# A change to a kernel

A Trainium2 kernel in raw Bass. Each change is traced through the code before it is run; then its result is given, and at the end why.

## The inputs

From the reference program:

~~~python
D_MODEL = 1024
BATCH = 1
SEQ = 256
DEPTH = 2
CHUNK = 64
EPS = 1e-6
ROPE_BASE = 10000.0
RET_HEADS = 4
RET_DIM = 128
RET_VDIM = 128
ATT_HEADS = 8
ATT_DIM = 64
ATT_LEFT_CHUNKS = 8
REL_CLIP = 128
REL_SIZE = CHUNK - 1 + REL_CLIP + 1
SB_HEADS = 16
SB_DIM = 64
SB_BLOCK = 128
N_EXPERTS = 16
N_GROUPS = 4
TOP_K = 2
D_EXPERT = 512
N_EVEN = (DEPTH + 1) // 2
N_ODD = DEPTH // 2
RET_W = RET_HEADS * RET_DIM
RET_VW = RET_HEADS * RET_VDIM
ATT_W = ATT_HEADS * ATT_DIM
EVEN_IN = 2 * RET_W + 2 * RET_VW + 3 * ATT_W
EVEN_MIX = RET_VW + ATT_W
EVEN_SPLITS = (RET_W, 2 * RET_W, 2 * RET_W + RET_VW, 2 * RET_W + 2 * RET_VW,
               2 * RET_W + 2 * RET_VW + ATT_W, 2 * RET_W + 2 * RET_VW + 2 * ATT_W)
SB_W = SB_HEADS * SB_DIM
ODD_IN = 3 * SB_W
HEAD_DIM = 64
N_A_LAYERS = DEPTH // 2
N_B_LAYERS = DEPTH - N_A_LAYERS
MEM_LEN = 256
MEM_HEADS = 4
MEM_W = MEM_HEADS * HEAD_DIM
RWKV_HEADS = (D_MODEL - MEM_W) // HEAD_DIM
RWKV_W = RWKV_HEADS * HEAD_DIM
BLOCK = 128
def setup_inputs(seed=0):
    out = dict(first_inputs(seed))
    for name, value in second_inputs(seed + 1).items():
        if name != "x":
            out[name + "_2"] = value
    return out
def setup_inputs(seed=0):
    import zlib
    import numpy as np
    out = dict(_drawn_inputs(seed))
    spreads = {}
    factors = {'att_q_norm_g': 8.0,
     'att_k_norm_g': 3.64,
     'ffn_pre_norm_2': 4.765,
     'mix_norm_2': 3.517,
     'ffn_post_norm_2': 5.769,
     'mem_norm_2': 8.0,
     'mem_q_norm_2': 8.0,
     'mem_k_norm_2': 8.0,
     'a_w_up_2': 5.368,
     'a_a0_2': 3.176,
     'a_kk_scale_2': 64.0,
     'a_k_a_2': 6.016,
     'a_lnx_g_2': 52.633,
     'a_lnx_b_2': 64.0,
     'b_q_norm_2': 8.0,
     'kv_norm_2': 22.355,
     'kv_k_norm_2': 21.697,
     'rel_bias_2': 17.36}
    for name, (base, spread) in spreads.items():
        noise = np.random.default_rng([zlib.crc32(name.encode()), seed]).standard_normal(out[name].shape)
        drawn = base * np.exp(spread * noise) if base else spread * noise
        out[name] = __import__('jax').numpy.asarray(drawn.astype(out[name].dtype))
    for name, factor in factors.items():
        out[name] = (out[name] * factor).astype(out[name].dtype)
    return out
~~~

## The kernel

This version passes the check below. Parts that the changes do not touch are left out, as marked.

~~~python
from contextlib import ExitStack
import math
import numpy as np
import concourse.bass as bass
from concourse import mybir
F32 = mybir.dt.float32
F32R = mybir.dt.float32r
BF16 = mybir.dt.bfloat16
U32 = mybir.dt.uint32
I32 = mybir.dt.int32
ALU = mybir.AluOpType
ACT = mybir.ActivationFunctionType
AX = mybir.AxisListType
P = 128
T = 256
NT = T // P
# ... lines 17 to 23 left out
CHUNK = 64
# ... lines 25 to 222 left out
SHIFTED = ["n_even", "n_moe0", "n_odd", "n_moe1"]
# ... lines 224 to 229 left out
HT, XN, PROJ, ROWS, WORK = 0, 2048, 4096, 11264, 15360
# ... lines 231 to 236 left out
NORM_OF = {"n_moe0": "even_out", "n_odd": "moe0", "n_moe1": "odd_out", "n_pre0": "moe1", "n_mix0": "pre0",
           "n_post0": "a_out", "n_kv": "post0", "n_mix1": "pre1", "n_post1": "b_out"}
STREAMED = list(NORM_OF)
def squares(nm):
    if nm not in STREAMED:
        return [(t, 0, D, 0, None) for t in range(NT)]
    src = NORM_OF[nm]
# ... lines 244 to 259 left out
def build(nc, a, out):
    ctx = ExitStack()
    with ctx:
        def sb(name, shape, dt=F32):
            return ctx.enter_context(nc.sbuf_tensor(name, shape, dt))
        sems = {}
        def sem(name):
            if name not in sems:
                sems[name] = ctx.enter_context(nc.semaphore(name))
            return sems[name]
        scratch_bias = nc.dram_tensor("bias_rows", [20, 512], F32, kind="Internal").ap()
# ... lines 271 to 292 left out
        psum = ctx.enter_context(nc.psum_tensor("psum", [P, 8, 512], F32))
        def bank(b, n=1):
            return psum[:, b, :] if n == 1 else psum[:, b:b + n, :].rearrange("p b n -> p (b n)")
        def view(off, *dims):
            n = int(np.prod(dims))
            v = pool[:, off:off + n]
            if len(dims) == 2:
                return v.rearrange("p (a b) -> p a b", a=dims[0])
            if len(dims) == 3:
                return v.rearrange("p (a b c) -> p a b c", a=dims[0], b=dims[1])
            return v
        off = 0
        K = {}
# ... lines 306 to 308 left out
        ident = K["ident"]
# ... lines 310 to 410 left out
        slots_a, slots_b = view(HT, KD, T), view(PROJ + ADA_W, KD, P)
# ... lines 412 to 425 left out
        q_mem_a = view(PROJ + 5120, NT, 256)
        F = view(PROJ, SHIFT_TILES, T)
        sh_tmp = [view(PROJ + 5632 + 260 * i, 260) for i in range(4)]
        W = [view(WORK + 1536 * i, 6, T) for i in range(6)]
        Wf = [view(WORK + 1536 * i, 1536) for i in range(6)]
        Fr, Fk, Fv = F[:, 0:6, :], F[:, 6:12, :], F[:, 12:18, :]
        rw_reset = view(XN + D, T)
        rk_cols = view(HT + 1536, 6, 2)
        ka_rest = view(HT + 1548, 6)
        q_mem_t = view(PROJ + 5632, 2, T)
        mem_p = [view(XN, 2, T), view(XN + 1280, 2, T)]
        mem_pt = [view(PROJ + 6144 + 512 * i, 512) for i in range(2)]
        e_up, e_down = view(ROWS, 1536), view(ROWS + 1536, 6, T)
        key_norm = W[5][0:12, 0, :]
        head_spread = view(ROWS, 768)[0:12]
        v_tok, b_tok, k_tok = (view(WORK + 1536 * i, NT, 768) for i in range(3))
        TT = pool[:, ROWS:ROWS + 1536].rearrange("p (i m n) -> p i m n", i=6, m=4)
# ... lines 443 to 452 stand in the diff
        out_m = [
            pool[:, WORK + 4608 + 512 * r:WORK + 5120 + 512 * r].rearrange("p (e w t n) -> p e w t n", e=2, w=2, t=NT)
            for r in range(2)]
        state = pool[:, WORK + 7680:WORK + 8832].rearrange("p (c i n) -> p c i n", c=3, i=6)
        y_r = xn[:, :, 0:768]
        yc = view(WORK + 4608, NT, 768)
        y_add = rwkv_par[:, 0:1536].rearrange("p (t n) -> p t n", t=NT)
        kd_t = view(PROJ, 6, T)
        v_d = view(PROJ + 1536, NT, 768)
        kd = view(WORK, NT, 768)
        q_d = view(PROJ + 3072, NT, D)
        qd_t = view(PROJ + 5120, 8, T)
# ... lines 465 to 467 left out
        def job(kind, h, t):
            half = slice(64 * (h % 2), 64 * (h % 2) + 64)
            halves = [slice(64 * e, 64 * e + 64) for e in range(2)]
            qs, n = slice(P * t, P * t + P), P * (t + 1)
# ... lines 472 to 551 left out
        def _(sp):
# ... lines 553 to 562 left out
            def load(n, src, k):
                s = PL.pieces[n]["slot"]
                sp.dma_start(piece(n).rearrange("p (k n) -> p k n", k=k), src).then_inc(sem(f"landed{s}"), 16)
            def static_piece(n):
# ... lines 567 to 571 left out
                if kind == "ada":
                    src = a["ada_w"][0].rearrange("(p t) n -> p (t n)", t=KD)
                    load(n, src[:, what * PIECE:(what + 1) * PIECE].unsqueeze(1), 1)
                elif kind == "gemm":
                    name, o, cols, k0, ks = what
                    src = {"even_in": a["even_w_in"][0], "even_out": a["even_w_out"][0], "odd_in": a["odd_w_in"][0],
# ... lines 578 to 580 left out
                elif kind == "rwkv":
                    for m, (o, src) in enumerate((
# ... lines 583 to 586 left out
                        sp.dma_start(rows[:, o:o + src.shape[1]], src).then_inc(sem("rwkv_in"), 16)
# ... lines 588 to 590 left out
            def moe(name):
# ... lines 592 to 594 left out
                for n in range(m["first"], m["first"] + 6 * NE):
# ... lines 596 to 602 left out
                    if kind in ("pgate", "pup", "pdown"):
                        w = a[{"pgate": "exp_w_gate", "pup": "exp_w_up", "pdown": "exp_w_down"}[kind]]
                        dst = piece(n).rearrange("p (k e n) -> p k e n", k=2, e=2)
                        for e in range(2):
                            src = w[layer, 4 * group[3] + 2 * c + e]
                            if kind == "pdown":
                                src = src[P * half:P * half + P, :].rearrange("p (h n) -> p h n", h=2)
                            else:
                                src = src.rearrange("(k p) n -> p k n", p=P)[:, 2 * half:2 * half + 2, :]
                            sp.dma_start(dst[:, :, e, :], src).then_inc(sem(f"landed{pc['slot']}"), 16)
# ... lines 613 to 632 left out
        def _(pl):
            pl.dma_start(cact[:, :], a["c"].rearrange("a (p t) -> p (a t)", t=KD)).then_inc(sem("c_in"), 16)
            def mem_weights(layer, half):
                src = a["mem_w_kv_2"][layer].rearrange("(k p) n -> p k n", p=P)[:, 4 * half:4 * half + 4, :]
                pl.dma_start(mem_w[layer][half], src).then_inc(sem("mem_w1" if layer else f"mem_w0{half}"), 16)
# ... lines 638 to 666 left out
            def toeplitz(dst, row, t):
                n = P * (t + 1)
                src = bass.AP(tensor=scratch_bias.tensor, offset=row * 512 + 128 - P * t, ap=[[1, P], [1, n]])
# ... lines 670 to 744 left out
        def flat(v):
            return v if len(v.shape) == 2 else v.rearrange("p a b -> p (a b)")
# ... lines 747 to 781 left out
        def _(pe):
            def transposes(nm, *ready):
                for r in ready:
                    pe.wait_ge(sem(r[0]), r[1])
                for i, (srcs, _) in enumerate(TRS[nm]):
                    B = TR_BASE[nm] + i
# ... lines 788 to 836 left out
            def gemm(nm, beside=None):
# ... lines 838 to 846 left out
                for c in range(g["n"]):
# ... lines 848 to 854 left out
                    for lo, cols, k0, ks in g["parts"][c]:
# ... lines 856 to 858 left out
                        if kind in ("feat", "shift"):
                            for f in range(2):
                                fs, dst = slice(P * f, P * f + P), bank(pair + lo // 256)[:, T * f:T * f + T]
# ... lines 862 to 867 left out
                        else:
                            for t in range(NT):
                                ts, dst = slice(P * t, P * t + P), bank(pair + t)[:, lo:lo + cols]
# ... lines 871 to 1436 left out
            for i in range(6):
                m = pe.matmul(bank(6)[0:12, 0:T], K["head_slide"][:, 10 - 2 * i:22 - 2 * i], W[4][:, i, :], start=i == 0,
# ... lines 1439 to 1468 left out
            for t in range(NT):
                for i in range(6):
                    m = pe.matmul(bank(0)[:, 12 * t + 2 * i:12 * t + 2 * i + 2], W[4][:, i, P * t:P * t + P],
                                  rk_cols[:, i, :], start=True, stop=True)
            m.then_inc(sem("rw_bonus_ps"), 1)
            transposes("rw_b", ("rw_scaled", 2))
            transposes("rw_k", ("rw_scaled", 3))
            pe.wait_ge(sem("rw_scaled"), 4)
            transposed("rw_k")
            halves = [slice(64 * e, 64 * e + 64) for e in range(2)]
# ... lines 1479 to 1570 stand in the diff
                new = (b, half) not in begun
                begun.add((b, half))
                return new
            for i in range(7):
                if i < 6:
                    if i > 0:
                        pe.wait_ge(sem("rw_bk"), i)
                    for w, left in enumerate((W[5], Fk)):
                        for t in range(NT):
                            for q in range(2):
                                tk, o = slice(P * t + 64 * q, P * t + 64 * q + 64), P * w + 64 * t
                                for e in range(2):
                                    m = pe.matmul(bank(4 + e)[halves[q], o:o + 64], left[halves[e], i, tk],
                                                  Fr[halves[e], i, tk], start=True, stop=True)
                                    m_last[e] = m
                    for m in m_last:
# ... lines 1587 to 1589 left out
                    for m4 in range(4):
                        t, o = m4 % 2, 128 * i + 64 * (m4 // 2)
                        for w, right in enumerate((kk_tok, U)):
                            for hq in halves:
                                m = pe.matmul(bank(3)[hq, P * m4 + 64 * w:P * m4 + 64 * w + 64], TT[hq, i, m4, :],
                                              right[hq, t, o:o + 64], start=True, stop=True)
                                m_last[hq.start // 64] = m
                    for m in m_last:
                        m.then_inc(sem("rw_gh_ps"), 1)
                if i >= 1:
# ... lines 1600 to 1607 left out
                    for t in range(NT):
                        for e, q in quarters:
                            m_last[q] = pe.matmul(bank(6 + q)[halves[e], 256 + 64 * t:320 + 64 * t], neg_g[r][halves[q], t, halves[e]],
                                                  out_m[r][halves[q], e, 0, t, :], start=first(6 + q, e), stop=True,
                                                  skip_group_check=True)
                        ahead = [(e, q, slice(P * j + 64 * e, P * j + 64 * e + 64)) for e, q in quarters if 2 * t + q < 3]
                        for e, q, cols in ahead:
                            pe.matmul(bank(6 + q)[halves[e], 64 * t:64 * t + 64], neg_g[r][halves[q], t, halves[e]],
                                      b_tok[halves[q], t, cols], start=False, stop=True, skip_group_check=True)
# ... lines 1617 to 1661 left out
            m_last[0].then_inc(sem("pe_rows"), 1)
# ... lines 1663 to 1665 left out
            m_last[0].then_inc(sem("rw_y_ps"), 1)
# ... lines 1667 to 1707 left out
        def _(act):
# ... lines 1709 to 1719 left out
            def mem_moved(l):
# ... lines 1721 to 1723 left out
                act.activation(mem_keys_tok[:, l], ps[:, :, 0:256], ACT.Copy).then_inc(sem("mem_moved"), 1)
# ... lines 1725 to 1788 left out
            def gemm(nm, last=None, first=None, after=None):
# ... lines 1790 to 1793 left out
                for c in range(g["n"]):
                    G = g["base"] + c
                    kind, dst = gemm_dst(nm, c)
# ... lines 1797 to 1818 left out
                    if kind == "copy":
                        d = dst[:, 0, :]
                        act.activation(d, ps[:, 0:d.shape[1]], ACT.Copy).then_inc(sem("ev_act"), 1)
# ... lines 1822 to 1828 left out
                    elif kind == "shift":
                        for f in range(4):
# ... lines 1831 to 1834 left out
                            act.activation(tmp[:, 1:T + 1], bank(2 * (G % 4) + f // 2)[:, T * (f % 2):T * (f % 2) + T],
                                           ACT.Copy, scale=rcols[:, n:n + 1]).then_inc(sem("shift_mu"), 1)
                    if 2 * c + 4 < count:
                        split_piece(nm, 2 * c + 4, 2 * c + 4)
            def transposes(nm):
                for i, (srcs, dst) in enumerate(TRS[nm]):
                    B = TR_BASE[nm] + i
                    if B % 2 == 0:
                        act.wait_ge(sem("tr_done"), B + 1)
                        src = bank(4 + B % 4)[:, 0:P * len(srcs)]
                        act.activation(dst, src if len(dst.shape) == 2 else src.rearrange("p (t n) -> p t n", t=NT),
                                       ACT.Copy).then_inc(sem("tr_act"), 1)
            def even_turned(nm, some):
                for i in some:
                    B = TR_BASE[nm] + i
# ... lines 1850 to 1852 left out
            def heads_squares(n, parts):
                for dst, v in zip(SQUARED[n], parts):
                    act.activation(dst, v, ACT.Square).then_inc(sem("heads_sq"), 1)
# ... lines 1856 to 1866 left out
            def mix_split(nm, blocks):
                for i in blocks:
                    b, at = MIX[nm][i]
                    act.wait_ge(sem("mix_ps"), MIX_BASE[nm] + i + 1)
                    act.activation(flat(h_hi[:, 2 * b:2 * b + 2, :]), bank(at), ACT.Copy).then_inc(sem("h_split_hi"), 1)
            def swiglu(nm, beside=None):
# ... lines 1873 to 1877 left out
                def low(kind, c, out_):
                    b = 4 if kind == "gate" else 6
                    act.wait_ge(sem("w_used"), U0 + FFN_AT[kind, c] + 1)
                    act.activation(out_, psum[:, b:b + 2, T:2 * T], ACT.Copy).then_inc(sem("low_moved"), 1)
                split(2)
                for c in range(FFN_CHUNKS):
# ... lines 1884 to 1888 left out
                    act.activation(flat(hid[c % 2]), flat(hid[c % 2]), ACT.Silu).then_inc(sem("silu_done"), 1)
# ... lines 1890 to 1894 left out
            def attention(kind, beside=None):
                jobs, base = JOBS[kind], JOB_BASE[kind]
                probs, probs_t = probs_of(kind)
                for j in range(len(jobs) + 1):
                    J = base + j
                    if j < len(jobs):
# ... lines 1901 to 1905 left out
                        src, segs = logits(j, groups), len(groups[0])
                        dst = probs[j % 2]
# ... lines 1908 to 1924 left out
            def row_moved(n, b):
                act.wait_ge(sem("mod_rows"), n)
                act.activation(grow[1][n - 3], bank(b, 2), ACT.Copy).then_inc(sem("mod_rows_in"), 1)
# ... lines 1928 to 1934 left out
            def even_first(c):
# ... lines 1936 to 1942 left out
                if c == 6:
                    for i in range(2):
                        act.wait_ge(sem("ret_pv"), i + 1)
                        act.activation(xn[:, :, T * i:T * i + T].rearrange("p t (h n) -> p h t n", n=P),
                                       bank(4 + i).rearrange("p (h t n) -> p h t n", h=2, t=NT), ACT.Copy).then_inc(sem("ret_moved"), 1)
# ... lines 1948 to 1958 left out
            def beside_att(j):
                if j == 0:
                    act.wait_ge(sem("mod_rows"), 1)
                    act.activation(grow[0][0], bank(6, 2), ACT.Copy).then_inc(sem("mod_rows_in"), 1)
# ... lines 1963 to 1975 left out
            def router(layer):
                act.wait_ge(sem("router_ps"), layer + 1)
                act.activation(rt_sc, bank(4)[:, 0:2 * NE], ACT.Sigmoid).then_inc(sem("router_sig"), 1)
                if layer == 0:
                    act.wait_ge(sem("mod_rows"), 2)
                    act.activation(grow[0][1], bank(0, 2), ACT.Copy).then_inc(sem("mod_rows_in"), 1)
                act.wait_ge(sem("comb_ps"), 2 * layer + 1)
                act.activation(flat(comb_b[:, 0:2, :]), bank(6), ACT.Copy).then_inc(sem("side_act"), 1)
            def moe(nm, norm_nm):
# ... lines 1985 to 2000 left out
                def pair_turned(q):
                    act.wait_ge(sem("pair_hid"), 9 * layer + 4 * q + 3)
                    act.activation(pair_hid_t[q], bank(6), ACT.Copy).then_inc(sem("pair_hid"), 1)
                def pair_out():
                    act.wait_ge(sem("pair_used"), 24 * layer + 24)
                    act.activation(pair_y, bank(6, 2), ACT.Copy).then_inc(sem("pair_hid"), 1)
                for n in range(3):
                    split(n)
                for c in range(WIDE):
# ... lines 2010 to 2014 left out
                    act.activation(flat(hid[c % 2]), bank(4), ACT.Silu).then_inc(sem("silu_done"), 1)
                    if c == 0:
                        split(3)
                        act.wait_ge(sem("sel_T_ps"), 2 * layer + 1)
                        act.activation(flat(sel_t[:, 0:2, :]), bank(6), ACT.Copy).then_inc(sem("side_act"), 1)
# ... lines 2020 to 2045 left out
                def turned(e):
                    act.wait_ge(sem("hid_turned"), SPARSE * layer + e + 1)
                    act.activation(flat(hid_hi[:, e % 2]), bank(2), ACT.Copy).then_inc(sem("hid_round"), 1)
                slots(0)
                slots(1)
                for e in range(SPARSE):
# ... lines 2052 to 2060 left out
                    act.activation(flat(hid[e % 2]), bank(4), ACT.Silu).then_inc(sem("silu_done"), 1)
# ... lines 2062 to 2085 left out
            for s in range(2, 11):
                if s < 8:
                    soft(s)
                if 2 <= s <= 9:
# ... lines 2090 to 2093 left out
                    act.activation(sb_a[p % 3], psum[:, 2 * (p % 3):2 * (p % 3) + 2, 0:384], ACT.Exp).then_inc(sem("sb_exp"), 1)
                if s >= 3:
                    p = s - 3
                    act.wait_ge(sem("sb_pv"), 2 * p + 2)
                    act.activation(h_hi[:, p, :], bank(6 + p % 2)[:, 0:T], ACT.Copy).then_inc(sem("h_split_hi"), 1)
# ... lines 2099 to 2113 left out
            def low_parts():
# ... lines 2115 to 2117 left out
                for i in range(6):
                    m = act.activation(W[4][:, i, :], Fk[:, i, :], ACT.Square, scale=rcols[:, 32 + i:33 + i])
# ... lines 2120 to 2122 left out
            for i in range(6):
                m = act.activation(W[0][:, i, :], bank(i // 2)[:, T * (i % 2):T * (i % 2) + T], ACT.Sigmoid,
                                   bias=rcols[:, 20 + i:21 + i])
            m.then_inc(sem("rw_sig"), 1)
            for i in range(6):
                m = act.activation(W[1][:, i, :], bank(3 + i // 2)[:, T * (i % 2):T * (i % 2) + T], ACT.Sigmoid,
# ... lines 2129 to 2134 left out
            for n in range(3):
                m = act.activation(flat(gate)[:, 512 * n:512 * n + 512], bank((7, 0, 1)[n]), ACT.Copy)
# ... lines 2137 to 2139 left out
            for i in range(6):
                m = act.activation(W[4][:, i, :], W[1][:, i, :], ACT.Identity, scale=rcols[:, 38 + i:39 + i],
# ... lines 2142 to 2144 left out
            def decays(j):
                if j == 1:
                    act.wait_ge(sem("rw_prepared"), 1)
                    act.activation(Wf[0], Wf[0], ACT.Exp, scale=-DECAY).then_inc(sem("rw_dec"), 1)
                elif j == 2:
                    act.activation(e_up, Wf[2], ACT.Exp, scale=DECAY).then_inc(sem("rw_dec"), 1)
                elif j == 3:
                    act.activation(flat(e_down), Wf[2], ACT.Exp, scale=-DECAY).then_inc(sem("rw_dec"), 1)
            attention("mem0", decays)
            for nm in ("rw_v", "rw_kk", "rw_b", "rw_k"):
# ... lines 2155 to 2184 stand in the diff
                    src = bank(3).rearrange("p (e t w n) -> p w t e n", e=2, t=NT, w=2)
                    for w, dst in enumerate((neg_g[i % 2], neg_h[i % 2])):
                        m = act.activation(dst.rearrange("p t (e n) -> p t e n", e=2), src[:, w], ACT.Copy, scale=-1.0)
                    m.then_inc(sem("rw_gh"), 1)
                if i >= 1:
                    j = i - 1
                    act.wait_ge(sem("rw_turn_ps"), 2 * j + 2)
                    act.wait_ge(sem("rw_r"), j + 1)
                    cols = slice(64 * j, 64 * j + 64)
                    act.activation(turn[:, :, 0:3:2, cols], bank(6)[:, 0:T].rearrange("p (w c n) -> p w c n", w=2, c=2),
                                   ACT.Copy)
                    act.activation(turn[:, :, 1, cols], bank(7)[:, 0:T].rearrange("p (w n) -> p w n", w=2)[:, :, 0:64],
                                   ACT.Copy).then_inc(sem("rw_b"), 1)
# ... lines 2198 to 2200 left out
            act.activation(y_r[:, 0, :], bank(0, 3)[:, 0:768], ACT.Copy).then_inc(sem("rw_y"), 1)
            act.wait_ge(sem("rw_y"), 1)
            act.activation(U[:, 0, :], y_r[:, 0, :], ACT.Square).then_inc(sem("rw_ysq"), 1)
# ... lines 2204 to 2206 left out
            act.activation(U[:, 1, :], bank(0, 3)[:, 768:1536], ACT.Square).then_inc(sem("rw_ysq"), 1)
# ... lines 2208 to 2241 left out
        def _(dve):
# ... lines 2243 to 2247 left out
            def diag_of(nm, tiles=range(NT)):
# ... lines 2249 to 2256 left out
                for t in tiles:
# ... lines 2258 to 2266 left out
                    dve.tensor_scalar(norm_diag[:, t, :], ident, rstd[:, t:t + 1], None, ALU.mult).then_inc(sem("norm_xn"), 1)
            def norm(nm):
# ... lines 2269 to 2290 left out
                for k in range(KD):
                    gain = NGAIN[nm][:, k:k + 1]
                    dve.wait_ge(sem("norm_T"), 8 * n + k + 1)
                    if nm in SHIFTED:
                        m4 = 4 * SHIFTED.index(nm) + k // 2 + 1
# ... lines 2296 to 2299 left out
                        dve.wait_ge(sem("norm_act" if k % 2 else "norm_dve"), m4)
# ... lines 2301 to 2306 left out
            def gemm(nm, then=None, first=None, beside=None):
# ... lines 2308 to 2311 left out
                for c in range(g["n"]):
# ... lines 2313 to 2315 left out
                    kind, dst = gemm_dst(nm, c)
# ... lines 2317 to 2372 left out
            def transposes(nm):
                for i, (srcs, dst) in enumerate(TRS[nm]):
                    B = TR_BASE[nm] + i
                    if B % 2 == 1:
                        dve.wait_ge(sem("tr_done"), B + 1)
                        src = bank(4 + B % 4)[:, 0:P * len(srcs)]
# ... lines 2379 to 2453 left out
            def swiglu(nm, then=None, beside=None):
# ... lines 2455 to 2460 left out
                def gate_sum(c):
                    dve.wait_ge(sem("low_moved"), 2 * (L0 + c) + 1)
                    h = hid[c % 2]
                    dve.tensor_tensor(h, h, psum[:, 4:6, 0:T], ALU.add).then_inc(sem("hid_part"), 1)
                def product(c):
# ... lines 2466 to 2472 left out
                    dve.tensor_copy(flat(hid_hi[:, c % 2]), flat(h)).then_inc(sem("hid_round"), 1)
# ... lines 2474 to 2503 left out
            def mod_cols(layer, halves, n):
                dve.wait_ge(sem("mod_cols"), n)
                ps = bank((0, 2, 3)[n - 1])
                for j in halves:
                    cols = ps[:, 0 if layer else 2 * KD * j:2 * KD if layer else 2 * KD * j + 2 * KD]
                    dst = mcols[:, layer, 2 * j:2 * j + 2].rearrange("p j k -> p (j k)")
# ... lines 2510 to 2636 left out
            def router(layer):
# ... lines 2638 to 2716 left out
                dve.tensor_copy(flat(comb_b[:, 2:4, :]), bank(7)).then_inc(sem("side_dve"), 1)
            comb_slots, comb_pairs = small[:, 288:300], small[:, 300:302]
            def moe(nm, norm_nm, then):
# ... lines 2720 to 2724 left out
                def product(c):
# ... lines 2726 to 2728 left out
                    dve.tensor_tensor(flat(h), flat(h), bank(5), ALU.mult).then_inc(sem("hid_part"), 1)
# ... lines 2730 to 2735 left out
                    dve.tensor_copy(flat(hid_hi[:, c % 2]), flat(h)).then_inc(sem("hid_round"), 1)
# ... lines 2737 to 2934 left out
            dve.tensor_copy(head_spread.rearrange("p (h n) -> p h n", h=12), bc(ident[0:12, 0:12].unsqueeze(2), [12, 12, 64]))
# ... lines 2936 to 2940 left out
            def prepare(j):
# ... lines 2942 to 2944 left out
                elif j == 1:
                    dve.wait_ge(sem("rw_sig"), 3)
                    step(dve.tensor_tensor(flat(Fk), flat(Fk), Wf[4], ALU.mult))
                elif j == 2:
                    dve.tensor_tensor(Wf[4], flat(Fr), flat(Fk), ALU.mult).then_inc(sem("rw_prepared"), 1)
# ... lines 2950 to 2957 left out
            for i in range(6):
                m = dve.scalar_tensor_tensor(
                    out=W[3][:, i, :], in0=Fk[:, i, :], scalar=rcols[:, 32 + i:33 + i],
# ... lines 2961 to 2966 left out
            dve.tensor_tensor(flat(Fk), flat(Fk), e_up, ALU.mult).then_inc(sem("rw_scaled"), 1)
            transposes("rw_kk")
            dve.wait_ge(sem("rw_dec"), 3)
            dve.tensor_tensor(flat(Fr), flat(Fr), flat(e_down), ALU.mult)
            transposes("rw_b")
            for c in range(4):
                m = dve.tensor_copy(pend[:, :, c:c + 1], e_down[:, :, 64 * c + 63:64 * c + 64])
            dve.wait_ge(sem("rw_bonus_ps"), 1)
            dve.tensor_copy(bonus, bank(0)[:, 0:24]).then_inc(sem("rw_scaled"), 1)
            transposes("rw_k")
            levels = par[:, 3072:3456].rearrange("p (l n) -> p l n", l=6)
            strict, inc = par[:, 3456:3520], par[:, 3520:3584]
            def tiles(v):
                return v.rearrange("p (m n) -> p m n", n=CHUNK)
            def over(mask, *dims):
# ... lines 2982 to 3006 stand in the diff
                    dve.wait_ge(sem("rw_bk_ps"), 2 * i + 2)
                    dve.tensor_tensor(out_m[i % 2].rearrange("p e w t n -> p e (w t) n"),
                                      psum[:, 4:6, 0:T].rearrange("p e (m n) -> p e m n", m=4), over(inc, 2, 4), ALU.mult)\
                       .then_inc(sem("rw_bk"), 1)
                if i >= 1:
                    dve.wait_ge(sem("rw_turn_ps"), 2 * i)
                    r_t = Fr[:, i - 1, :].rearrange("p (t q n) -> p q t n", t=NT, q=2)
                    dve.tensor_tensor(r_t, r_t, psum[:, 6:8, 256:384].rearrange("p q (t n) -> p q t n", t=NT), ALU.add)\
                       .then_inc(sem("rw_r"), 1)
                if i < 2:
                    by_head = y_add[:, i, :].rearrange("p (h d) -> p h d", h=12)
                    step(dve.tensor_tensor(by_head, v_tok[:, i, :].rearrange("p (h d) -> p h d", h=12),
# ... lines 3019 to 3030 left out
            for c in range(3):
                if c > 0:
                    dve.wait_ge(sem("rw_s_ps"), 2 * c)
                src = bank(3 + c)[:, 0:384] if c else turn[:, 1, 0, :]
                dve.tensor_tensor(state[:, c], src.rearrange("p (i n) -> p i n", i=6),
                                  bc(pend[:, :, c:c + 1], [P, 6, 64]), ALU.mult).then_inc(sem("rw_state"), 1)
            for t in range(NT):
                cols, out_t = slice(12 * t, 12 * t + 12), yc[:, t, :]
                dve.wait_ge(sem("rw_ysq"), t + 1)
                step(dve.tensor_reduce(hss[:, cols], U[:, t, :].rearrange("p (h d) -> p h d", h=12), AX.X, ALU.add))
# ... lines 3041 to 3113 left out
~~~

## The check

Each version is built for the chip and then run in the instruction-level simulator with its race detector on. The run must end, and the outputs must be finite and agree with the reference within bounds. A version can fail by a data race, a semaphore race, a deadlock, NaN or inf, wrong values, a read of memory that it has not written, or a refusal by the build. The simulator fills memory that was never written with NaN and refuses most reads of bytes that still belong to an earlier tile.

## Change 1, to the kernel above

~~~diff
--- before.py
+++ after.py
@@ -443,10 +443,11 @@
         U = view(WORK + 6144, NT, 768)
         gate = view(HT, NT, 768)
         kk_tok = xn[:, :, 0:768]
-        t_lt = [[view(PROJ + 3072 + 512 * r + 256 * s_, 4, CHUNK) for s_ in range(2)] for r in range(2)]
-        t_t = [view(PROJ + 4096 + 256 * s_, 4, CHUNK) for s_ in range(2)]
-        t_x = [view(PROJ + 4608 + 256 * s_, 4, CHUNK) for s_ in range(2)]
-        t_m = [view(PROJ + 5120 + 256 * s_, 4, CHUNK) for s_ in range(2)]
+        t_lt = [[view(PROJ + 3072 + 768 * r + 256 * s_, 4, CHUNK) for s_ in range(3)] for r in range(2)]
+        t_t = [view(PROJ + 4608 + 256 * s_, 4, CHUNK) for s_ in range(3)]
+        t_x = [view(PROJ + 5376 + 256 * s_, 4, CHUNK) for s_ in range(3)]
+        t_m = [view(PROJ + 6144 + 256 * s_, 4, CHUNK) for s_ in range(3)]
+        T_BANK, TT_BANK, X_BANK = (2, 3, 6), (4, 5, 7), (0, 1, 0)
         turn = pool[:, ROWS + 1536:ROWS + 3840].rearrange("p (w c n) -> p w c n", w=2, c=3)
         neg_g = [view(PROJ + 5632 + 512 * r, NT, P) for r in range(2)]
         neg_h = [view(PROJ + 5888 + 512 * r, NT, P) for r in range(2)]
@@ -1479,92 +1480,101 @@
             eye = par[:, 3584:3648]
             four_eye = eye.unsqueeze(1).to_broadcast([P, 4, CHUNK])
             def chunk_products(g, banks, left, right, swapped=False):
-                for s in range(2):
+                for s in range(3):
                     for t in range(NT):
                         for q in range(2):
                             tk, o = slice(P * t + 64 * q, P * t + 64 * q + 64), P * s + 64 * t
                             for e in range(2):
-                                m = pe.matmul(bank(banks[e])[halves[1 - q if swapped else q], o:o + 64], left[halves[e], 2 * g + s, tk],
-                                              right[halves[e], 2 * g + s, tk], start=True, stop=True)
+                                m = pe.matmul(bank(banks[e])[halves[1 - q if swapped else q], o:o + 64], left[halves[e], 3 * g + s, tk],
+                                              right[halves[e], 3 * g + s, tk], start=True, stop=True)
                                 m_last[e] = m
             m_last = [None, None]
             def first_level(g):
-                for s in range(2):
-                    pe.matmul(bank(2 + 2 * s)[:, 0:T], ident, four_eye, start=True, stop=False, skip_group_check=True)
                 chunk_products(g, (0, 1), W[3], W[5])
                 for m in m_last:
                     m.then_inc(sem("rw_x_ps"), 1)
-            def later(g):
+            def others(g):
+                chunk_products(g, (4, 5), Fk, W[3])
+                for m in m_last:
+                    m.then_inc(sem("rw_l_ps"), 1)
+                if g > 0:
+                    pe.wait_ge(sem("rw_tt1"), 12)
+                    pe.wait_ge(sem("rw_u"), 3)
                 chunk_products(g, (6, 7), W[5], W[3], swapped=True)
                 for m in m_last:
                     m.then_inc(sem("rw_l_ps"), 1)
-            later(0)
+            def seeds(g):
+                for s in range(3):
+                    if s == 2:
+                        pe.wait_ge(sem("rw_lt"), 3 * g + 3)
+                    pe.matmul(bank(T_BANK[s])[:, 0:T], ident, four_eye, start=True, stop=False, skip_group_check=True)
+                    pe.wait_ge(sem("rw_x"), 18 * g + s + 1)
+                    for q in range(2):
+                        pe.matmul(bank(T_BANK[s])[halves[1 - q], 0:T], eye[halves[q]], flat(t_x[s])[halves[q]], start=False,
+                                  stop=False, skip_group_check=True).then_inc(sem("rw_t_ps"), 1)
+            def transposes_of(g, l, s, both):
+                i = 3 * g + s
+                for m4 in range(4):
+                    cols = slice(64 * m4, 64 * m4 + 64)
+                    if both:
+                        for q in range(2):
+                            m = pe.matmul(bank(T_BANK[s])[halves[1 - q], cols], TT[halves[q], i, m4, :], t_x[s][halves[q], m4, :],
+                                          start=False, stop=l == 4, skip_group_check=True)
+                            if m4 == 3:
+                                m.then_inc(sem("rw_t_ps"), 1)
+                    for q in range(2):
+                        m = pe.matmul(bank(TT_BANK[s])[halves[q], cols], t_x[s][halves[q], m4, :],
+                                      TT[halves[q], i, m4, :] if l else eye[halves[q]], start=False, stop=l == 5,
+                                      skip_group_check=True)
+                        if m4 == 3:
+                            m.then_inc(sem("rw_tt_ps"), 1)
+            def next_blocks(g, l):
+                for s in range(3):
+                    pe.wait_ge(sem("rw_t"), 15 * g + 3 * l + s + 1)
+                    if s == 2:
+                        pe.wait_ge(sem("rw_x"), 18 * g + 3 * l + 4)
+                    for m4 in range(4):
+                        for q in range(2):
+                            m = pe.matmul(bank(X_BANK[s])[halves[q], 64 * m4:64 * m4 + 64], t_lt[g][s][halves[1 - q], m4, :],
+                                          t_t[s][halves[1 - q], m4, :], start=True, stop=True)
+                            m_last[q] = m
+                    for m in m_last:
+                        m.then_inc(sem("rw_x_ps"), 1)
             first_level(0)
-            for g in range(3):
-                for l in range(6):
-                    for s in range(2):
-                        i = 2 * g + s
-                        pe.wait_ge(sem("rw_x"), 12 * g + 2 * l + s + 1)
-                        if l > 0:
-                            pe.wait_ge(sem(f"rw_tt{s}"), 6 * g + l)
-                        if l == 0:
-                            for q in range(2):
-                                pe.matmul(bank(2 + 2 * s)[halves[1 - q], 0:T], eye[halves[q]], flat(t_x[s])[halves[q]], start=False,
-                                          stop=False, skip_group_check=True).then_inc(sem("rw_t_ps"), 1)
-                        if l == 0:
-                            if g > 0:
-                                pe.wait_ge(sem(f"rw_tt{s}"), 6 * g)
-                            pe.matmul(bank(3 + 2 * s)[:, 0:T], ident, four_eye, start=True, stop=False,
-                                      skip_group_check=True)
-                        for m4 in range(4):
-                            cols = slice(64 * m4, 64 * m4 + 64)
-                            if 0 < l < 5:
-                                for q in range(2):
-                                    m = pe.matmul(bank(2 + 2 * s)[halves[1 - q], cols], TT[halves[q], i, m4, :],
-                                                  t_x[s][halves[q], m4, :], start=False, stop=l == 4, skip_group_check=True)
-                                    if m4 == 3:
-                                        m.then_inc(sem("rw_t_ps"), 1)
-                            for q in range(2):
-                                m = pe.matmul(bank(3 + 2 * s)[halves[q], cols], t_x[s][halves[q], m4, :],
-                                              TT[halves[q], i, m4, :] if l else eye[halves[q]], start=False, stop=l == 5,
-                                              skip_group_check=True)
-                                if m4 == 3:
-                                    m.then_inc(sem("rw_tt_ps"), 1)
+            others(0)
+            for g in range(2):
+                seeds(g)
+                pe.wait_ge(sem("rw_m"), 3 * g + 3)
+                for s in range(3):
+                    pe.matmul(bank(TT_BANK[s])[:, 0:T], ident, four_eye, start=True, stop=False, skip_group_check=True)
+                    transposes_of(g, 0, s, False)
+                next_blocks(g, 0)
+                for l in range(1, 6):
+                    for s in range(3):
+                        pe.wait_ge(sem("rw_x"), 18 * g + 3 * l + s + 1)
+                        if s == 0:
+                            pe.wait_ge(sem("rw_tt0"), 6 * g + l)
+                        else:
+                            pe.wait_ge(sem("rw_tt1"), 12 * g + 2 * l + s - 2)
+                        transposes_of(g, l, s, l < 5)
                     if l < 5:
-                        if l == 0:
-                            pe.wait_ge(sem("rw_lt"), 2 * g + 2)
-                        for s in range(2):
-                            pe.wait_ge(sem("rw_t"), 10 * g + 2 * l + s + 1)
-                            for m4 in range(4):
-                                for q in range(2):
-                                    m = pe.matmul(bank(s)[halves[q], 64 * m4:64 * m4 + 64], t_lt[g % 2][s][halves[1 - q], m4, :],
-                                                  t_t[s][halves[1 - q], m4, :], start=True, stop=True)
-                                    m_last[q] = m
-                            for m in m_last:
-                                m.then_inc(sem("rw_x_ps"), 1)
-                    if l == 0:
-                        chunk_products(g, (6, 7), Fk, W[3])
-                        for m in m_last:
-                            m.then_inc(sem("rw_l_ps"), 1)
-                    if l == 2:
-                        pe.wait_ge(sem("rw_m"), 2 * g + 2)
-                        for s in range(2):
-                            i = 2 * g + s
-                            for m4 in range(4):
-                                for hq in halves:
-                                    v = v_tok[hq, m4 % 2, P * i + 64 * (m4 // 2):P * i + 64 * (m4 // 2) + 64]
-                                    m = pe.matmul(bank(6 + s)[hq, 64 * m4:64 * m4 + 64], t_m[s][hq, m4, :], v,
-                                                  start=True, stop=True)
-                                    m_last[hq.start // 64] = m
-                            for m in m_last:
-                                m.then_inc(sem("rw_u_ps"), 1)
-                    if l == 4 and g < 2:
-                        pe.wait_ge(sem("rw_u"), 2 * g + 2)
-                        later(g + 1)
-                    if l == 5 and g < 2:
-                        first_level(g + 1)
-            pe.wait_ge(sem("rw_tt0"), 18)
-            pe.wait_ge(sem("rw_tt1"), 18)
+                        next_blocks(g, l)
+                for s in range(3):
+                    i = 3 * g + s
+                    for m4 in range(4):
+                        for hq in halves:
+                            v = v_tok[hq, m4 % 2, P * i + 64 * (m4 // 2):P * i + 64 * (m4 // 2) + 64]
+                            m = pe.matmul(bank(T_BANK[s])[hq, 64 * m4:64 * m4 + 64], t_m[s][hq, m4, :], v, start=True, stop=True)
+                            m_last[hq.start // 64] = m
+                    for m in m_last:
+                        m.then_inc(sem("rw_u_ps"), 1)
+                if g == 0:
+                    first_level(1)
+                    pe.wait_ge(sem("rw_tt0"), 6)
+                    pe.wait_ge(sem("rw_tt1"), 11)
+                    others(1)
+            pe.wait_ge(sem("rw_tt0"), 12)
+            pe.wait_ge(sem("rw_tt1"), 24)
             pe.wait_ge(sem("rw_u"), 6)
             y_ps, begun = bank(0, 3), set()
             def first(b, half):
@@ -2155,30 +2165,28 @@
                 transposes(nm)
             halves = [slice(64 * e, 64 * e + 64) for e in range(2)]
             def later(g):
-                act.wait_ge(sem("rw_l_ps"), 4 * g + 2)
-                for s in range(2):
-                    act.activation(t_lt[g % 2][s].rearrange("p (e t) n -> p e (t n)", e=2),
+                act.wait_ge(sem("rw_l_ps"), 4 * g + 4)
+                for s in range(3):
+                    act.activation(t_lt[g][s].rearrange("p (e t) n -> p e (t n)", e=2),
                                    psum[:, 6:8, P * s:P * s + P], ACT.Copy).then_inc(sem("rw_lt"), 1)
             later(0)
-            for g in range(3):
+            for g in range(2):
                 for l in range(6):
-                    for s in range(2):
-                        i = 2 * g + s
-                        if l < 5:
-                            act.wait_ge(sem("rw_t_ps"), 20 * g + 4 * l + 2 * s + 2)
-                            act.activation(flat(t_t[s]), bank(2 + 2 * s)[:, 0:T], ACT.Copy).then_inc(sem("rw_t"), 1)
-                        if s == 1:
-                            act.wait_ge(sem("rw_tt_ps"), 24 * g + 4 * l + 4)
-                            act.activation(flat(TT[:, i]), bank(5)[:, 0:T], ACT.Copy).then_inc(sem("rw_tt1"), 1)
-                    if l == 3:
-                        for s in range(2):
-                            i = 2 * g + s
-                            act.wait_ge(sem("rw_u_ps"), 2 * i + 2)
-                            act.activation(U[:, :, P * i:P * i + P].rearrange("p t (e n) -> p t e n", e=2),
-                                           bank(6 + s)[:, 0:T].rearrange("p (e t n) -> p t e n", e=2, t=NT), ACT.Copy)\
-                               .then_inc(sem("rw_u"), 1)
-                    if l == 5 and g < 2:
-                        later(g + 1)
+                    if l < 5:
+                        for s in range(3):
+                            act.wait_ge(sem("rw_t_ps"), 30 * g + 6 * l + 2 * s + 2)
+                            act.activation(flat(t_t[s]), bank(T_BANK[s])[:, 0:T], ACT.Copy).then_inc(sem("rw_t"), 1)
+                    for s in (1, 2):
+                        act.wait_ge(sem("rw_tt_ps"), 36 * g + 6 * l + 2 * s + 2)
+                        act.activation(flat(TT[:, 3 * g + s]), bank(TT_BANK[s])[:, 0:T], ACT.Copy).then_inc(sem("rw_tt1"), 1)
+                for s in range(3):
+                    i = 3 * g + s
+                    act.wait_ge(sem("rw_u_ps"), 2 * i + 2)
+                    act.activation(U[:, :, P * i:P * i + P].rearrange("p t (e n) -> p t e n", e=2),
+                                   bank(T_BANK[s])[:, 0:T].rearrange("p (e t n) -> p t e n", e=2, t=NT), ACT.Copy)\
+                       .then_inc(sem("rw_u"), 1)
+                if g == 0:
+                    later(1)
             for i in range(7):
                 if i < 6:
                     act.wait_ge(sem("rw_gh_ps"), 2 * i + 2)
@@ -2982,25 +2990,26 @@
                 for _ in dims:
                     mask = mask.unsqueeze(1)
                 return bc(mask, [P, *dims, CHUNK])
-            for g in range(3):
-                for l in range(6):
-                    for s in range(2):
-                        if l == 0:
-                            dve.wait_ge(sem("rw_x_ps"), 22 * g + 2)
-                            src = psum[:, 0:2, P * s:P * s + P].rearrange("p e (t n) -> p e t n", t=NT)
-                            dst, mask = t_x[s].rearrange("p (e t) n -> p e t n", e=2), over(levels[:, 0, :], 2, NT)
-                        else:
-                            dve.wait_ge(sem("rw_x_ps"), 22 * g + 4 * l + 2 * s)
-                            src, dst, mask = tiles(bank(s)[:, 0:T]), t_x[s], over(levels[:, l, :], 4)
-                        dve.tensor_tensor(dst, src, mask, ALU.mult).then_inc(sem("rw_x"), 1)
-                    dve.wait_ge(sem("rw_tt_ps"), 24 * g + 4 * l + 2)
-                    dve.tensor_copy(flat(TT[:, 2 * g]), bank(3)[:, 0:T]).then_inc(sem("rw_tt0"), 1)
-                    if l == 1:
-                        dve.wait_ge(sem("rw_l_ps"), 4 * g + 4)
-                        for s in range(2):
-                            src = psum[:, 6:8, P * s:P * s + P].rearrange("p e (t n) -> p e t n", t=NT)
-                            dve.tensor_tensor(t_m[s].rearrange("p (e t) n -> p e t n", e=2), src, over(strict, 2, NT),
-                                              ALU.mult).then_inc(sem("rw_m"), 1)
+            for g in range(2):
+                for s in range(3):
+                    dve.wait_ge(sem("rw_x_ps"), 32 * g + 2)
+                    dve.tensor_tensor(t_x[s].rearrange("p (e t) n -> p e t n", e=2),
+                                      psum[:, 0:2, P * s:P * s + P].rearrange("p e (t n) -> p e t n", t=NT),
+                                      over(levels[:, 0, :], 2, NT), ALU.mult).then_inc(sem("rw_x"), 1)
+                dve.wait_ge(sem("rw_l_ps"), 4 * g + 2)
+                for s in range(3):
+                    dve.tensor_tensor(t_m[s].rearrange("p (e t) n -> p e t n", e=2),
+                                      psum[:, 4:6, P * s:P * s + P].rearrange("p e (t n) -> p e t n", t=NT),
+                                      over(strict, 2, NT), ALU.mult).then_inc(sem("rw_m"), 1)
+                dve.wait_ge(sem("rw_tt_ps"), 36 * g + 2)
+                dve.tensor_copy(flat(TT[:, 3 * g]), bank(TT_BANK[0])[:, 0:T]).then_inc(sem("rw_tt0"), 1)
+                for l in range(1, 6):
+                    for s in range(3):
+                        dve.wait_ge(sem("rw_x_ps"), 32 * g + 6 * l + 2 * s - 2)
+                        dve.tensor_tensor(t_x[s], tiles(bank(X_BANK[s])[:, 0:T]), over(levels[:, l, :], 4), ALU.mult)\
+                           .then_inc(sem("rw_x"), 1)
+                    dve.wait_ge(sem("rw_tt_ps"), 36 * g + 6 * l + 2)
+                    dve.tensor_copy(flat(TT[:, 3 * g]), bank(TT_BANK[0])[:, 0:T]).then_inc(sem("rw_tt0"), 1)
             dve.wait_ge(sem("rw_gate"), 2)
             for i in range(7):
                 if i < 6:
~~~

### Trace

1. Hunks in order.
   - Hunk 1: three-slot views. t_lt is at PROJ+3072..4608, t_t 4608..5376, t_x 5376..6144, t_m 6144..6912. New tables: T_BANK (2,3,6), TT_BANK (4,5,7), X_BANK (0,1,0).
   - Hunk 2 (PE): two groups of three instead of three groups of two. It adds `others`, `seeds`, `transposes_of`, `next_blocks`; it touches every PSUM bank and rw_x_ps, rw_l_ps, rw_t_ps, rw_tt_ps, rw_u_ps, with waits on rw_x, rw_t, rw_lt, rw_m, rw_tt0, rw_tt1, rw_u.
   - Hunk 3 (ACT): t_lt, t_t, TT for s=1,2 and U.
   - Hunk 4 (DVE): t_x, t_m, TT for s=0.

2. SBUF overlap. PROJ = 4096 and ROWS = 11264, so the area holds 7168 columns; 6912 fits. neg_g[0] (5632..5888) lies on t_x[1], neg_h[0] (5888..6144) on t_x[2], neg_g[1] on t_m[0], and neg_h[1] (6400..6656) on t_m[1]. Does ACT overwrite them too early? It writes neg_g after `rw_gh_ps`, which PE raises after its final reads of t_x (level 5, group 1) and t_m (U products). MATMULs complete in program order, as the Trainium skill's TensorE page says, so those reads are finished. DVE's last t_x write precedes a PE read that waited on rw_x. Closed.

3. Older tenants. Fv is 3072..4608, q_mem_t 5632..6144, mem_pt 6144..7168. t_x now covers q_mem_t and t_m covers mem_pt. The first write to t_x waits `rw_x_ps` 2 and to t_m waits `rw_l_ps` 2, both raised by PE after the rw_k transposes. ACT runs `attention("mem0", decays)` before its rw_v transposes, so PE's memory attention must come before those too. The PE attention lines are left out, but the printed order supports this. Closed on that basis.

4. First trip on PE. `first_level(0)` writes columns 0..383 of banks 0 and 1 (P*s+64t+64 ≤ 384), rw_x_ps = 2. Bank 0's bonus was read before rw_scaled 4, which PE waited on. `others(0)` fills 4,5 (rw_l_ps 2), then 6,7 (rw_l_ps 4). Banks 4 to 7 held transposes; `transposed("rw_k")` stands before, its body left out. The old code also entered 6, 7 and 4 directly after it, and bank 5 (odd B) is drained by the same DVE queue as bank 7. Closed.
   DVE reads 0,1 and then 4,5; ACT reads 6:8 after rw_l_ps 4. No bank is shared at those moments.

5. `seeds(0)`. Bank 2 is seeded, rw_x 1 awaited, two half products added; bank 3 follows with rw_x 2. Bank 6 is seeded only after `rw_lt` 3, when ACT has emptied banks 6 and 7. rw_t_ps = 6. Then `rw_m` 3 shows DVE has left banks 4 and 5 before their seeds; bank 7 is covered by the earlier rw_lt wait. TT level 0 gives rw_tt_ps 2, 4, 6. Every seed has start=True over all 128 partitions, so per the Trainium skill's PSUM page the bits are cleared for the bank and then set on the columns the seed writes, and later start=False products there add. Closed.

6. Does X_BANK sharing bank 0 lose a block? Level 0 of `next_blocks`: s=0 writes bank 0 (rw_x_ps 4), s=1 bank 1 (6), s=2 waits rw_x 4 and then writes bank 0 (8). DVE's level 1 waits are 32g+6l+2s-2 = 4, 6, 8, and its first product makes rw_x 4. DVE must first copy TT at rw_tt_ps 2, already raised. At the next level s=0 rewrites bank 0 after `transposes_of(…, 2, …)` waited rw_x 6. First write over first_level data: rw_x 3 was awaited in seeds. Closed, with neither a race nor a cycle.

7. Counts, middle trip g=0, l=3. PE waits rw_x 10, 11, 12; DVE makes 3+3 per level, so 10..12 are level 3. rw_tt0 3 is level 2's copy. rw_tt1 is awaited at 5 and 6, the fifth and sixth ACT copies, i.e. level 2 for s=1 and s=2. rw_t_ps reaches 18+2s+2 for ACT's t_t[s] copy: 20, 22, 24. `next_blocks(0,3)` waits rw_t 10, 11, 12. Per group totals: rw_x_ps 2+30 = 32, rw_x 18, rw_t_ps 30, rw_t 15, rw_tt_ps 36, rw_tt0 6, rw_tt1 12. All strides in the diff match. Each semaphore has one producing engine.

8. Write-after-read inside a level.
   - t_t[s]: ACT overwrites after level l's rw_t_ps, raised after `next_blocks` l-1 read it.
   - T bank: PE adds at level l only after next_blocks l-1 waited all three rw_t copies.
   - t_x[s]: DVE overwrites after the next rw_x_ps, later on PE than the transposes that read it.
   - TT[:, i]: at m4=3 the T product reading TT precedes the TT product whose increment releases the copier. At m4=3 rw_t_ps rises for both q before the bank is read, and what PE then writes is another bank.
   All closed.

9. Level 5 and U. rw_x 16..18 are awaited; T is not touched. U products write banks 2, 3, 6 with start=True; ACT's last T read there was awaited by `next_blocks(g,4)` (rw_t 13..15). rw_u_ps becomes 2, 4, 6; ACT waits 2i+2. ACT reaches U after TT level 5, whose products PE issued earlier. T products write half 0 from row tile 1 and U writes it from row tile 0; level 5 and semaphore waits lie between, so the different-row-tile hazard of the PSUM page has no overlap.

10. Turn to group 1. `first_level(1)` writes banks 0,1 after rw_x 18. Banks 4,5: `rw_tt0` 6 and `rw_tt1` 11, where 11 is exactly s=1 of level 5. Banks 6,7: `rw_tt1` 12 and `rw_u` 3. ACT produces 12 before U, and U before `later(1)`, which waits rw_l_ps 8; PE's waits need nothing from later(1). DVE waits rw_x_ps 34 and rw_l_ps 6; t_m is overwritten after PE's U products. seeds(1) enters banks 2 and 3 after rw_u 3 and bank 6 after rw_lt 6. rw_m 6 frees 4,5. ACT's first wait is rw_t_ps 32, reached by seeds(1). No cycle.

11. Last trip. End waits: rw_tt0 12, rw_tt1 24, rw_u 6, equal to the totals. U of all six head pairs and TT of all six are then written. Following users of banks 0..3 and 4..7 come after these waits, and rw_x 36 covers banks 0 and 1. Omitted lines of the i loop could hold a stale count on a renamed total, but no printed line does.

12. Values. Head-pair index 3g+s covers 0..5 once in products, TT, v_tok and U. Levels 0..5 use the same masks as before; t_lt keeps the swapped halves and both-half product rule; t_m keeps `(e t)` order with U's `p (e t n)` reading. U sits on W[4], last read by the bonus products, while W[3], W[5] and Fk stay whole for `others(1)`. Operands stay in dim-0 partitions and start at 0 or 64. Closed.

13. Weighing. No fault was found. The riskiest new access is X for s=2 in bank 0 behind X for s=0; `pe.wait_ge(sem("rw_x"), 18 * g + 3 * l + 4)` closes it. Second is the wider reuse of q_mem_t and mem_pt space, ordered through PE. The version is expected to pass.

Verdict before the run: it passes the check (chance of passing: 88 in 100).

### Result

The version passed the check. It also gave the right result on a Trainium2 chip.

## Why change 1 passed

A near version failed with a data race:

~~~text
RaceCondition: Single-core race (core 0)
READ(pool) without proper synchronization with prior op WRITE(pool) which is DVE instruction #935, but this READ is only synchronized with DVE instructions through #934.
Prior Instruction I-19216 : DVE TensorTensor wait:S[rw_t]>=3 out=[dt.float32@pool_set+9728:[[24576, 128], [1, 256]]] in=[dt.float32@psum_set+512:[[4096, 128], [1, 256]], dt.float32@ring_set+3136:[[6144, 128], [0, 4], [1, 64]]] op=AluOpType.mult  update:S[rw_x]++1
[cut]
~~~

From that version to this one (the hunks that bear on the fault; 4 others are left out):

~~~diff
--- before.py
+++ after.py
@@ -1534,19 +1541,13 @@
                     for m in m_last:
                         m.then_inc(sem("rw_x_ps"), 1)
-            later(0)
             first_level(0)
+            others(0)
             for g in range(2):
                 seeds(g)
-                pe.wait_ge(sem("rw_lt"), 3 * g + 3)
-                chunk_products(g, (4, 5), Fk, W[3])
-                for m in m_last:
-                    m.then_inc(sem("rw_l_ps"), 1)
-                next_blocks(g, 0)
                 pe.wait_ge(sem("rw_m"), 3 * g + 3)
-                if g > 0:
-                    pe.wait_ge(sem("rw_tt1"), 12 * g)
                 for s in range(3):
                     pe.matmul(bank(TT_BANK[s])[:, 0:T], ident, four_eye, start=True, stop=False, skip_group_check=True)
                     transposes_of(g, 0, s, False)
+                next_blocks(g, 0)
                 for l in range(1, 6):
                     for s in range(3):
@@ -2998,19 +2997,16 @@
                                       psum[:, 0:2, P * s:P * s + P].rearrange("p e (t n) -> p e t n", t=NT),
                                       over(levels[:, 0, :], 2, NT), ALU.mult).then_inc(sem("rw_x"), 1)
-                dve.wait_ge(sem("rw_l_ps"), 4 * g + 4)
+                dve.wait_ge(sem("rw_l_ps"), 4 * g + 2)
                 for s in range(3):
                     dve.tensor_tensor(t_m[s].rearrange("p (e t) n -> p e t n", e=2),
                                       psum[:, 4:6, P * s:P * s + P].rearrange("p e (t n) -> p e t n", t=NT),
                                       over(strict, 2, NT), ALU.mult).then_inc(sem("rw_m"), 1)
+                dve.wait_ge(sem("rw_tt_ps"), 36 * g + 2)
+                dve.tensor_copy(flat(TT[:, 3 * g]), bank(TT_BANK[0])[:, 0:T]).then_inc(sem("rw_tt0"), 1)
                 for l in range(1, 6):
                     for s in range(3):
                         dve.wait_ge(sem("rw_x_ps"), 32 * g + 6 * l + 2 * s - 2)
-                        if l == 1:
-                            dve.wait_ge(sem("rw_t"), 15 * g + 3)
                         dve.tensor_tensor(t_x[s], tiles(bank(X_BANK[s])[:, 0:T]), over(levels[:, l, :], 4), ALU.mult)\
                            .then_inc(sem("rw_x"), 1)
-                    if l == 1:
-                        dve.wait_ge(sem("rw_tt_ps"), 36 * g + 2)
-                        dve.tensor_copy(flat(TT[:, 3 * g]), bank(TT_BANK[0])[:, 0:T]).then_inc(sem("rw_tt0"), 1)
                     dve.wait_ge(sem("rw_tt_ps"), 36 * g + 6 * l + 2)
                     dve.tensor_copy(flat(TT[:, 3 * g]), bank(TT_BANK[0])[:, 0:T]).then_inc(sem("rw_tt0"), 1)
~~~

The easiest break is `t_x[s]` at level 0. It has two kinds of reader on PE: the half products in `seeds` and the TT products of `transposes_of(g, 0, s, False)`. DVE overwrites it for level 1 on the wait `32 * g + 6 * l + 2 * s - 2`, that is `rw_x_ps` 4, 6, 8 in group 0. Those counts come from `next_blocks(g, 0)`, which now stands after the TT products. MATMULs complete in program order, as the Trainium skill's TensorE page states, so each count implies that the old blocks have been read.

The near version ran `next_blocks(g, 0)` first. DVE was then released by `rw_x_ps` and `rw_t` 3, neither of which followed the TT products. I-19216 writes `pool_set+9728`, which is PROJ+5632 or `t_x[1]`, from psum 512, bank 1: the level 1 product for s=1. The furthest DVE instruction that PE had waited for before that read was `rw_x` 4 in `next_blocks`, the s=0 product (`rw_m` 3, awaited after it, is earlier on DVE), which fits #934 against #935. The message does not name the reader; it is likely the level 0 TT product of s=1. By the same order s=0 would have been overwritten before its TT read, though ordered. The deciding rule, that another engine's overwrite must be ordered behind the last read, here by a wait on something after it, comes from the code and the message.

The trace in hindsight. Step 8 decided it: `t_x[s]` is overwritten "after the next rw_x_ps, later on PE than the transposes that read it". That is exactly the order which the near version lacked. Step 13 ranked the shared bank 0 as riskiest instead; its wait is also real, and step 6 counts it correctly.

The recount agrees: 32, 18, 30, 15, 36, 6 and 12 per group, and 11 is s=1 of level 5. Step 3 rested on the printed order of the left-out PE attention, step 4 on the left-out body of `transposed`, and step 11 on left-out lines of the i loop. The pass agrees with all three.

To carry over. When a block of reads is moved past the matmuls whose increments release the next overwrite of the same buffer, check that every reader still precedes that increment on its queue, not only the reader the semaphore was named for.
